# A change to a kernel

A Trainium2 kernel in Tile for eight cores. Each change is traced through the code before it is run; then its result is given, and at the end why.

## The inputs

From the reference program:

~~~python
D_MODEL = 2048
BATCH = 1
SEQ = 512
DEPTH = 1
HEAD_DIM = 64
A_HEADS = 16
A_KV_HEADS = 2
WINDOW = 128
BLOCK = 128
B_HEADS = 16
KV_RANK = 256
IDX_HEADS = 16
IDX_DIM = 64
TOPK_MAX = 256
NUM_BUCKETS = 32
MAX_DISTANCE = 128
D_FF = 5632
CONV_WIDTH = 3
EPS = 1e-6
NEG_INF = -1e30
IDX_SCALE = IDX_DIM ** -0.5 * IDX_HEADS ** -0.5
MIX_WIDTH = (A_HEADS + B_HEADS) * HEAD_DIM
A_Q = A_HEADS * HEAD_DIM
A_KV = A_KV_HEADS * HEAD_DIM
B_Q = B_HEADS * HEAD_DIM
I_Q = IDX_HEADS * IDX_DIM
IN_WIDTH = A_Q + 2 * A_KV + B_Q + KV_RANK + I_Q + IDX_DIM + IDX_HEADS
SPLIT_POINTS = (
    A_Q,
    A_Q + A_KV,
    A_Q + 2 * A_KV,
    A_Q + 2 * A_KV + B_Q,
    A_Q + 2 * A_KV + B_Q + KV_RANK,
    A_Q + 2 * A_KV + B_Q + KV_RANK + I_Q,
    A_Q + 2 * A_KV + B_Q + KV_RANK + I_Q + IDX_DIM,
)
kernel_name = "hymba_swa_dsa_convffn_adaln"
_drawn_inputs = setup_float32
def setup_float32(seed: int = 0) -> dict:
    key = jax.random.key(0)
    ks = jax.random.split(key, 20)
    f32 = jnp.float32
    nrm = lambda k, shape, s: jax.random.normal(k, shape, f32) * s
    return {
        "x": nrm(ks[0], (BATCH, SEQ, D_MODEL), 1.0),
        "c": nrm(ks[1], (BATCH, D_MODEL), 1.0),
        "w_mod": nrm(ks[2], (DEPTH, D_MODEL, 6 * D_MODEL), D_MODEL ** -0.5),
        "b_mod": nrm(ks[3], (DEPTH, 6 * D_MODEL), 0.02),
        "norm_attn": 1.0 + nrm(ks[4], (DEPTH, D_MODEL), 0.02),
        "w_in": nrm(ks[5], (DEPTH, D_MODEL, IN_WIDTH), D_MODEL ** -0.5),
        "attn_sinks": nrm(ks[6], (DEPTH, A_HEADS), 0.5),
        "kv_norm": 1.0 + nrm(ks[7], (DEPTH, KV_RANK), 0.02),
        "w_uk": nrm(ks[8], (DEPTH, B_HEADS, KV_RANK, HEAD_DIM), KV_RANK ** -0.5),
        "w_uv": nrm(ks[9], (DEPTH, B_HEADS, KV_RANK, HEAD_DIM), KV_RANK ** -0.5),
        "rel_bias": nrm(ks[10], (NUM_BUCKETS, A_HEADS + B_HEADS), 0.3),
        "w_out": nrm(ks[11], (DEPTH, MIX_WIDTH, D_MODEL), MIX_WIDTH ** -0.5),
        "norm_ffn": 1.0 + nrm(ks[12], (DEPTH, D_MODEL), 0.02),
        "w_up": nrm(ks[13], (DEPTH, D_MODEL, 2 * D_FF), D_MODEL ** -0.5),
        "conv_w": nrm(ks[14], (DEPTH, CONV_WIDTH, D_FF), CONV_WIDTH ** -0.5),
        "conv_b": nrm(ks[15], (DEPTH, D_FF), 0.02),
        "w_down": nrm(ks[16], (DEPTH, D_FF, D_MODEL), D_FF ** -0.5),
        "norm_final": 1.0 + nrm(ks[17], (D_MODEL,), 0.02),
    }
def setup_float32(seed=0):
    import zlib
    import numpy as np
    out = dict(_drawn_inputs(seed))
    spreads = {}
    factors = {'norm_attn': 5.738,
     'attn_sinks': 38.955,
     'kv_norm': 8.0,
     'norm_ffn': 4.123,
     'conv_b': 6.907,
     'norm_final': 8.224}
    for name, (base, spread) in spreads.items():
        noise = np.random.default_rng([zlib.crc32(name.encode()), seed]).standard_normal(out[name].shape)
        drawn = base * np.exp(spread * noise) if base else spread * noise
        out[name] = __import__('jax').numpy.asarray(drawn.astype(out[name].dtype))
    for name, factor in factors.items():
        out[name] = (out[name] * factor).astype(out[name].dtype)
    return out
def setup_inputs():
    return {k: jnp.asarray(v).astype(jnp.bfloat16) for k, v in setup_float32(0).items()}
~~~

## The kernel

This version passes the check below. Parts that the changes do not touch are left out, as marked.

~~~python
import math
import numpy as np
import ml_dtypes
import concourse.bass as bass
from concourse import mybir
F32 = mybir.dt.float32
F32R = mybir.dt.float32r
BF = mybir.dt.bfloat16
OP = mybir.AluOpType
AF = mybir.ActivationFunctionType
AX = mybir.AxisListType
G8 = [list(range(8))]
# ... lines 13 to 22 left out
def kernel(tc, ins, outs):
    nc = tc.nc
    pe, act, dve, pool_e, sync = nc.tensor, nc.scalar, nc.vector, nc.gpsimd, nc.sync
# ... lines 26 to 60 left out
    P = Pc.__enter__()
# ... lines 62 to 79 left out
    def psA(name, shape=(128, 512), dt=F32):
        return PS.tile(list(shape), dt, name=name, tag="A", bufs=4)
    def psB(name, shape=(128, 512), dt=F32):
        return PS.tile(list(shape), dt, name=name, tag="B", bufs=2)
    def psX(name, shape=(128, 512), dt=F32):
        return PS.tile(list(shape), dt, name=name, tag="X", bufs=2)
# ... lines 86 to 93 left out
    onesf = P.tile([128, 128], F32, name="onesf")
    mod = P.tile([128, 12], F32, name="mod")
    wuk = P.tile([128, 2, 2, 64], BF, name="wuk")
    wuv = P.tile([128, 2, 2, 64], BF, name="wuv")
    nfin = P.tile([128, 256], BF, name="nfin")
    sinkb = P.tile([128, 2], BF, name="sinkb")
# ... lines 100 to 112 left out
    snk = P.tile([128, 2], F32, name="snk")
    wukr = P.tile([128, 2, 128], F32R, name="wukr")
    mid_c = tc.sbuf_pool(name="mid", bufs=1)
    M = mid_c.__enter__()
    kia = M.tile([128, 8, 2, 64], BF, name="kia")
    qr = M.tile([128, 2, 8, 64], BF, name="qr")
    cka = M.tile([128, 8, 2, 64], F32R, name="cka")
    mka = M.tile([128, 8, 256], BF, name="mka")
    va = M.tile([128, 4, 64], BF, name="va")
    oT = [M.tile([128, 512], BF, name="oT%d" % a_) for a_ in range(2)]
    rel_t = [M.tile([128, 2, 256], F32, name="relt%d" % i, tag="relt%d" % i, bufs=1) for i in range(2)]
    junk_a, junk_d = (t_[:].rearrange("p a b -> p (a b)").bitcast(BF)[:, 0:512] for t_ in rel_t[:2])
    early_c = tc.sbuf_pool(name="early", bufs=1)
    E = early_c.__enter__()
    xs = M.tile([128, 4, 2048], BF, name="xs", tag="oga", bufs=1)
    wqi = E.tile([128, 16, 128], BF, name="wqi")
    wkw = E.tile([128, 16, 80], BF, name="wkw")
    kwh = E.tile([128, 16, 80], BF, name="kwh")
    kwl = E.tile([128, 16, 80], BF, name="kwl")
    gj = E.tile([128, 128], F32, name="gj")
    xo = E.tile([128, 16, 2, 64], BF, name="xo")
    wms = [E.tile([128, 16, 256], BF, name="wm%d" % s_) for s_ in range(2)]
    qx = E.tile([128, 16, 256], BF, name="qx")
    qih, qil = qx[:, :, 0:128], qx[:, :, 128:256]
    xT = E.tile([128, 16, 512], BF, name="xT")
    xTr = E.tile([128, 16, 512], F32R, name="xTr")
    xor_ = E.tile([128, 16, 64], F32R, name="xor_")
# ... lines 140 to 146 stand in the diff
    gs = E.tile([4, 640], BF, name="gs")
    qs = E.tile([128, 2, 8, 64], BF, name="qs")
    kf = E.tile([128, 64], F32, name="kf")
    S = E.tile([128, 256], F32, name="S")
# ... lines 151 to 158 stand in the diff
    def seg_load(dst, s_):
        sync.dma_start(out=dst, in_=wmod_v[:, :, bass.ds(pid * 256 + s_ * 2048, 256)])
    def gate(dst, src):
        pool_e.tensor_copy(out=dst, in_=src)
    def matvec(wt_, s_, ps_=psX):
        mp = ps_("mp", (128, 2, 2))
        for q in range(2):
            for k in range(16):
                pe.matmul(mp[:, q, :], lhsT=wt_[:, k, q * 128:(q + 1) * 128], rhs=csl[:, k, :], start=(k == 0), stop=(k == 15))
        tmp = P.tile([128, 2], F32, name="mvt%d" % s_)
        for q in range(2):
            i = s_ * 2 + q
            act.activation(out=tmp[:, q:q + 1], in_=mp[:, q, 0:1], func=AF.Identity, bias=vec1[:, i:i + 1])
            act.activation(out=mod[:, i:i + 1], in_=mp[:, q, 1:2], func=AF.Identity, bias=tmp[:, q:q + 1])
    def biascol(raw, lo_, n_, name, dup=False, scale=1.0):
        mp = psX("bp", (128, 2))
        for d in range(2 if dup else 1):
            for k in range(16):
                pe.matmul(mp[d * 64:d * 64 + n_, :], lhsT=raw[:, k, lo_:lo_ + n_], rhs=shl[:, k, :], start=(k == 0), stop=(k == 15))
        t0 = P.tile([128, 1], F32, name=name + "0")
        t = P.tile([128, 1], F32, name=name)
        act.activation(out=t0[:], in_=mp[:, 0:1], func=AF.Copy, scale=scale)
        act.activation(out=t[:], in_=mp[:, 1:2], func=AF.Identity, scale=scale, bias=t0[:])
# ... lines 182 to 196 stand in the diff
        for n in range(ntile):
            dve.tensor_scalar(out=dg[0:w, n, :], in0=identf[0:w, 0:w], scalar1=col[0:w, n:n + 1], scalar2=None, op0=OP.mult)
        for n in range(ntile):
            pe.matmul(bp_[:, n * w:(n + 1) * w], lhsT=onesf[0:w, :], rhs=dg[0:w, n, :], start=True, stop=True)
        t = E.tile([128, ntile * w], F32, name=name, tag="rbt%d" % ntile, bufs=1)
        act.copy(out=t[:], in_=bp_[:])
        return t
    def wftile(name, dt=F32R):
        return E.tile([128, 16, 128], dt, name=name, tag="wf", bufs=3)
# ... lines 206 to 214 left out
    seg_load(wms[1][:], 1)
    seg_load(wms[0][:], 0)
    dve.memset(stg[:], 0.0)
    dve.memset(onesf[:], 1.0)
    dve.tensor_copy(out=onesr[:], in_=onesf[:])
    cp = psB("cp", (128, 16), BF)
# ... lines 221 to 226 left out
    warm = psA("warm")
    def warmup(n_):
        for _ in range(n_):
            pe.matmul(warm[:, 0:256], lhsT=ident, rhs=cb[:], start=True, stop=True)
    vp1 = psB("vp1", (128, 32), BF)
    vec1 = P.tile([128, 32], F32, name="vec1")
    mp1 = psX("mp", (128, 2, 2))
    mp0 = psX("mp", (128, 2, 2))
    for mp_, w_ in ((mp1, wms[1]), (mp0, wms[0])):
# ... lines 236 to 240 left out
    for s_, mp_ in ((1, mp1), (0, mp0)):
        tmp = P.tile([128, 2], F32, name="mvt%d" % s_)
        dve.tensor_tensor(out=tmp[:], in0=mp_[:, :, 0], in1=vec1[:, s_ * 2:2 + s_ * 2], op=OP.add)
        dve.tensor_tensor(out=mod[:, s_ * 2:s_ * 2 + 2], in0=tmp[:], in1=mp_[:, :, 1], op=OP.add)
# ... lines 245 to 252 left out
    gate(wkw[0:1, 0, 0:1], m1s[0:1, 0:1])
    x_load(0)
    sync.dma_start(out=wkw[:], in_=win_v[:, :, 3584:3664])
# ... lines 256 to 261 left out
    for rt in range(2):
# ... lines 263 to 265 left out
    av = P.tile([128, 16], F32, name="av")
    shl = P.tile([128, 16, 2], BF, name="shl")
    avb = av[:].unsqueeze(2)
# ... lines 269 to 274 left out
    for ks in halves:
        dve.tensor_tensor(out=qif[:, ks, :], in0=wqi[:, ks, :], in1=avb[:, ks].to_broadcast([128, 8, 128]), op=OP.mult)
        act.copy(out=qih[:, ks, :], in_=qif[:, ks, :])
    for ks in halves:
# ... lines 279 to 281 left out
    def xT_block(q):
        for h_ in range(2):
# ... lines 284 to 288 left out
            ks = slice(q * 4 + h_ * 2, q * 4 + h_ * 2 + 2)
# ... lines 290 to 293 left out
        ks = slice(q * 4, q * 4 + 4)
# ... lines 295 to 309 left out
    for ks in halves:
        pool_e.tensor_tensor(out=kwf[:, ks, 0:80], in0=wkw[:, ks, :], in1=avb[:, ks].to_broadcast([128, 8, 80]), op=OP.mult)
# ... lines 312 to 316 left out
    for ks in halves:
        act.copy(out=kwh[:, ks, :], in_=kwf[:, ks, 0:80])
        pool_e.tensor_tensor(out=kwl[:, ks, :], in0=kwf[:, ks, 0:80], in1=kwh[:, ks, :], op=OP.subtract)
# ... lines 320 to 329 left out
    gr = psB("gr", (128, 128))
# ... lines 331 to 334 left out
    pool_e.tensor_tensor(out=wvs[:], in0=wva[:], in1=avb.to_broadcast([128, 16, 64]), op=OP.mult)
    wq3 = M.tile([128, 8192], BF, name="wq3", tag="oga", bufs=1)
    wckv = wq3[:, 0:4096].rearrange("p (k c) -> p k c", c=256)
    wqa = wq3[:, 4096:6144].rearrange("p (k c) -> p k c", c=128)
# ... lines 339 to 343 left out
    sync.dma_start(out=wckv, in_=win_v[:, :, 2304:2560])
    sync.dma_start(out=wqb, in_=win_v[:, :, bass.ds(pid * 128 + 1280, 128)])
    dve.tensor_copy(out=xTr[:, 0:4, :], in_=xT[:, 0:4, :])
    dve.scalar_tensor_tensor(out=gj[:], in0=gr[:], scalar=1.0, in1=identf, op0=OP.mult, op1=OP.mult, accum_out=stdo[:])
    st5 = P.tile([128, 5], F32, name="st5")
    rs5 = P.tile([128, 5], F32, name="rs5")
    dve.tensor_reduce(out=st5[:, 0:4], in_=ssqp[:], axis=AX.X, op=OP.add)
    dve.tensor_copy(out=st5[:, 4:5], in_=stdo[:])
    dve.tensor_scalar(out=st5[:], in0=st5[:], scalar1=1.0 / 2048, scalar2=1e-6, op0=OP.mult, op1=OP.add)
# ... lines 353 to 356 left out
    wkaf = wftile("wkaf")
    for k in range(16):
        act.activation(out=wkaf[:, k, :].rearrange("p (d c) -> p d c", d=2), in_=wka[:, k, :].unsqueeze(1).to_broadcast([128, 2, 64]), func=AF.Copy, scale=av[:, k:k + 1])
    stdB = rowbc(std, "stdB", 4, 128)
    rBo = rowbc(rsto, "rBo", 1, 64)
    dve.tensor_copy(out=xTr[:, 4:8, :], in_=xT[:, 4:8, :])
    for k_ in (2, 3):
        pool_e.tensor_copy(out=xTr[:, k_ * 4:k_ * 4 + 4, :], in_=xT[:, k_ * 4:k_ * 4 + 4, :])
    pool_e.tensor_copy(out=xor_[:], in_=xo[:, :, 0, :])
    qf = E.tile([128, 512], F32, name="qf", tag="pj", bufs=1)
    dve.scalar_tensor_tensor(out=qf[:], in0=stdB[:], scalar=bqi[:], in1=qip[:], op0=OP.mult, op1=OP.add)
    qsv = qs[:].rearrange("p x s (n i) -> p x n s i", n=4)
    qfv = qf[:].rearrange("p (n s i) -> p n s i", n=4, s=8)
    act.copy(out=qsv[:, 0], in_=qfv)
    gp, gp2 = psX("gp", (4, 512)), psX("gp2", (4, 128))
    pe.matmul(gp[:], lhsT=rel[:], rhs=onehs[:, 0:512], start=True, stop=True)
    pe.matmul(gp2[:], lhsT=rel[:], rhs=onehs[:, 512:640], start=True, stop=True)
    act.copy(out=gs[:, 0:512], in_=gp[:])
    act.copy(out=gs[:, 512:640], in_=gp2[:])
    kip = psB("kip", (128, 64))
# ... lines 377 to 381 left out
    dve.tensor_scalar(out=kf[:], in0=kf[:], scalar1=bki[:], scalar2=None, op0=OP.add)
    dve.tensor_copy(out=kis[:, 0, :], in_=kf[:])
    dve.tensor_tensor(out=kis[:, 1, :], in0=kf[:], in1=kis[:, 0, :], op=OP.subtract)
    dve.tensor_tensor(out=qsv[:, 1], in0=qfv, in1=qsv[:, 0], op=OP.subtract)
    with tc.collective(replica_groups=G8, shared_outs=[qr[:], kia[:]], sems=2) as cc:
        inc2 = cc.remote_dma_broadcast_einops(kia[:], kis[:], remote_sem=cc.sems[1], repeat="R p b t -> S p R b t")
# ... lines 388 to 402 stand in the diff
    sync.dma_start(out=xown[:], in_=x_v[:, :, bass.ds(pid * 256, 256)])
    sync.dma_start(out=nfin[:], in_=ins["norm_final"][bass.ds(pid * 256, 256)].unsqueeze(0).to_broadcast([128, 256]))
    for w in range(3):
        sync.dma_start(out=stg[w * 6:w * 6 + 5, :], in_=ins["conv_w"][0][w, bass.ds(pid * 704, 640)].rearrange("(j p) -> j p", p=128))
# ... lines 407 to 415 stand in the diff
        pool_e.tensor_tensor(out=wcf[rt][:], in0=wckv[:, :, rt * 128:(rt + 1) * 128], in1=avb.to_broadcast([128, 16, 128]), op=OP.mult)
    mone = P.tile([128, 2], F32, name="mone")
    mhalf = P.tile([128, 1], F32, name="mhalf")
# ... lines 419 to 424 stand in the diff
    rstB = stdB
    dve.reciprocal(out=rstB[:], in_=stdB[:])
    def proj(wf, ps_, ks=range(16), pp=None):
        pp = ps_("pp") if pp is None else pp
        for k in ks:
            pe.matmul(pp[:], lhsT=wf[:, k, :], rhs=xTr[:, k, :], start=(k == 0), stop=(k == 15))
        return pp
    kcv = kia[:].rearrange("p r b (n i) -> p b n r i", n=4)
    rel_t += [E.tile([128, 2, 256], F32, name="relx%d" % i, tag=("pj", "pk")[i], bufs=1) for i in range(2)]
    cnt = 0
    kap = None
    for rp in range(4):
        sps = [psA("sp%d" % j, (128, 2, 256)) for j in range(2)]
        for r2 in range(2):
            R = rp * 2 + r2
            for ti, (qx_, kx) in enumerate(((0, 0), (1, 0), (0, 1))):
                for g in range(2):
# ... lines 442 to 447 stand in the diff
            rt_ = rel_t[(rp % 2) * 2 + j]
            act.activation(out=rt_[:], in_=sps[j][:], func=AF.Relu)
            for r2 in range(2):
                h = (rp * 2 + r2) * 2 + j
# ... lines 452 to 454 left out
                else:
                    dve.scalar_tensor_tensor(out=a_[:], in0=rt_[:, r2, :], scalar=wt[:, h:h + 1], in1=(a_[:] if cnt else cmask[:]), op0=OP.mult, op1=OP.add)
                cnt += 1
    dve.tensor_tensor(out=S[:], in0=S[:], in1=wk[:], op=OP.add)
    for r in range(16):
        cur = S if r == 0 else wk
# ... lines 461 to 478 stand in the diff
    def proj_out(pp, b_, name, scale):
        t1 = E.tile([128, 512], F32, name=name + "1", tag="pj", bufs=1)
        t2 = E.tile([128, 512], F32, name=name + "2", tag="pk", bufs=1)
        act.copy(out=t1[:], in_=pp[:])
        pool_e.tensor_tensor(out=t2[:], in0=t1[:], in1=rstB[:], op=OP.mult)
        o = M.tile([128, 512], F32R, name=name, tag=name, bufs=1)
        act.activation(out=o[:], in_=t2[:], func=AF.Identity, bias=b_[:], scale=scale)
# ... lines 486 to 492 stand in the diff
    for rt in range(2):
        act.activation(out=kcs[:, rt, :], in_=ckt[:, rt, :], func=AF.Copy, scale=vec1[:, 30 + rt:31 + rt])
# ... lines 495 to 516 stand in the diff
    dve.tensor_reduce(out=thr[:], in_=mx, axis=AX.X, op=OP.min)
    dve.tensor_scalar(out=msk[:], in0=S[:], scalar1=thr[:], scalar2=NEG, op0=OP.is_lt, op1=OP.mult)
# ... lines 519 to 524 stand in the diff
        for n in (2 * i, 2 * i + 1):
            kb0, nk = max(n - 1, 0), (256 if n else 128)
            for j in range(2):
                o = sps[j][:, n % 2, 0:nk]
                pe.matmul(o, lhsT=qaT[j * 64:(j + 1) * 64, n * 128:(n + 1) * 128], rhs=kaT[j * 64:(j + 1) * 64, kb0 * 128:kb0 * 128 + nk], start=True, stop=False)
                pe.matmul(o, lhsT=rident, rhs=bst[:, j, 512 - nk:512], start=False, stop=True)
# ... lines 531 to 554 stand in the diff
        tpp = psX("tpA", (128, 2, 2, 128), BF)
        for j in range(2):
            for b in range(nb):
                pe.transpose(tpp[:, j, b, :], pr[:, j, b * 128:(b + 1) * 128], ident)
        pt = M.tile([128, 2, 2, 128], BF, name="ptA", tag="ptA", bufs=2)
        act.copy(out=pt[:, :, 0:nb, :], in_=tpp[:, :, 0:nb, :])
# ... lines 561 to 586 stand in the diff
    act.copy(out=vec[:], in_=vp[:])
    oga = M.tile([128, 2, 8, 512], BF, name="oga", tag="oga", bufs=1)
    early_c.__exit__(None, None, None)
    late_c = tc.sbuf_pool(name="late", bufs=1, reuse_waits="tile")
    L = late_c.__enter__()
    wua = [L.tile([128, 8, 768], BF, name="wua0")]
    actl = L.tile([128, 2, 8, 512], BF, name="actl")
    wub = [L.tile([128, 8, 640], BF, name="wub0")]
    wo = L.tile([128, 16, 256], BF, name="wo")
    wua.append(L.tile([128, 8, 768], BF, name="wua1"))
    wub.append(L.tile([128, 8, 640], BF, name="wub1"))
    wd = L.tile([128, 6, 8, 256], BF, name="wd")
    h2t = L.tile([128, 8256], BF, name="h2t")
# ... lines 600 to 602 left out
    def wus(m_, R, t_):
        return wua[m_][:, R, t_ * 128:(t_ + 1) * 128] if t_ < 6 else wub[m_][:, R, (t_ - 6) * 128:(t_ - 5) * 128]
    def wua_load(m_):
        sync.dma_start(out=wua[m_][:, :, 0:704], in_=wup_v[:, m_, :, bass.ds(pid * 704, 704)])
        sync.dma_start(out=wua[m_][:, :, 704:768], in_=wup_v[:, m_, :, bass.ds(pid * 704 + 5632 + 640, 64)])
# ... lines 608 to 613 stand in the diff
    sh2a = P.tile([128, 8, 2], F32, name="sh2a")
    m2s = P.tile([128, 2], F32, name="m2s")
    a2 = P.tile([128, 2], F32, name="a2")
    pool_e.tensor_scalar(out=a2[:], in0=mod[:, 8:10], scalar1=1.0, scalar2=None, op0=OP.add)
    pool_e.tensor_tensor(out=a2[:], in0=a2[:], in1=vec1[:, 28:30], op=OP.mult)
    pool_e.tensor_copy(out=m2s[:], in_=mod[:, 6:8])
# ... lines 620 to 622 left out
    oap = psB("oap")
    obp = psB("obp")
    sb = {}
    def b_logits(n):
        nk = (n + 1) * 128
        sb[n] = sps = [psA("sB") for j in range(2)]
        for j in range(2):
            o = sps[j][:, 0:nk]
            pe.matmul(o, lhsT=qbT[j * 64:(j + 1) * 64, n * 128:(n + 1) * 128], rhs=kBT[j * 64:(j + 1) * 64, 0:nk], start=True, stop=False)
        for j in range(2):
            pe.matmul(sps[j][:, 0:nk], lhsT=rident, rhs=bst[:, 2 + j, 512 - nk:512], start=False, stop=(n == 0))
        for j in range(2):
# ... lines 635 to 658 stand in the diff
            pt = L.tile([128, 4, 128], BF, name="ptB", tag="ptB", bufs=3)
            if j == 0:
                act.copy(out=pt[:, 0:n + 1, :], in_=tpp[:, 0:n + 1, :])
            else:
                dve.tensor_copy(out=pt[:, 0:n + 1, :], in_=tpp[:, 0:n + 1, :])
            sb["pt", n].append(pt)
    def b_pv(n):
# ... lines 666 to 696 stand in the diff
    act.copy(out=oT[1][:], in_=obp[:])
    with tc.collective(replica_groups=G8, shared_outs=[oga[:, 1]], sems=1, stream="o2") as cc:
        inc = cc.remote_dma_broadcast_einops(oga[:, 1], oT[1][:], remote_sem=cc.sems[0], repeat="R p f -> S p R f")
        cc.wait_inc(cc.sems[0], inc, acquire=[oga[:, 1]])
    shl2 = P.tile([128, 2, 8, 2], BF, name="shl2")
    s2v = sh2a[:].rearrange("p r m -> p m r")
    pool_e.tensor_copy(out=shl2[:, :, :, 0], in_=s2v)
    pool_e.tensor_tensor(out=shl2[:, :, :, 1], in0=s2v, in1=shl2[:, :, :, 0], op=OP.subtract)
    xoT = L.tile([128, 2, 512], BF, name="xoT")
    xtp = psA("xtp", (128, 2, 512), BF)
    for m_ in range(2):
        for n in range(4):
            pe.transpose(xtp[:, m_, n * 128:(n + 1) * 128], xown[:, n, m_ * 128:(m_ + 1) * 128], ident)
    act.copy(out=xoT[:], in_=xtp[:])
    mix = [psX("mix%d" % m_) for m_ in range(2)]
# ... lines 712 to 719 stand in the diff
        for t_ in range(11):
            for k in range(8):
                pe.matmul(bup[:, t_, :], lhsT=wus(m_, k, t_), rhs=shl2[:, m_, k, :], start=(k == 0), stop=(k == 7))
        t = P.tile([128, 11], F32, name="bu%d" % m_)
        act.copy(out=t[:], in_=bup[:, :, 0])
        dve.tensor_tensor(out=t[:], in0=t[:], in1=bup[:, :, 1], op=OP.add)
        return t
    x1 = L.tile([128, 2, 512], F32, name="x1")
    y1 = L.tile([128, 2, 512], BF, name="y1", tag="cnat", bufs=1)
    sq = L.tile([128, 2, 512], F32R, name="sq", tag="sq", bufs=1)
    for m_ in range(2):
        for R in range(8):
            pe.matmul(mix[m_][:], lhsT=wo[:, 8 + R, m_ * 128:(m_ + 1) * 128], rhs=oga[:, 1, R, :], start=False, stop=(R == 7))
        dve.scalar_tensor_tensor(out=x1[:, m_, :], in0=mix[m_][:], scalar=mod[:, 4 + m_:5 + m_], in1=xoT[:, m_, :], op0=OP.mult, op1=OP.add)
        act.activation(out=y1[:, m_, :], in_=x1[:, m_, :], func=AF.Copy, scale=a2[:, m_:m_ + 1])
# ... lines 735 to 737 left out
        act.activation(out=sq[:, m_, :], in_=x1[:, m_, :], func=AF.Square)
    sqr = psB("sqr", (1, 512))
# ... lines 740 to 742 left out
    act.copy(out=sqw[:], in_=sqr[:])
    sqp = psB("sqp", (128, 4))
    for n in range(4):
        pe.matmul(sqp[:, n:n + 1], lhsT=sqw[0:1, n * 128:(n + 1) * 128], rhs=onesf[0:1, 0:1], start=True, stop=True)
# ... lines 747 to 752 left out
    gate(wub[1][0:1, 0, 0:1], h2a[0:1, 1, 0, 0:1])
    wub_load(1)
# ... lines 755 to 757 left out
    actm = M.tile([128, 2, 8, 512], BF, name="actm", tag="oga", bufs=1)
    seg5 = actm[:, 1].rearrange("p r t -> p (r t)").rearrange("p (k c) -> p k c", c=256)
    seg_load(seg5, 5)
    slots = [actl[:, 0], actl[:, 1], actm[:, 0], actm[:, 1]]
# ... lines 762 to 766 left out
    def up_half(t_, m_):
        if m_ == 0:
            ups[t_] = psA("up")
# ... lines 770 to 775 left out
    dve.tensor_reduce(out=rs2t[:], in_=ssa[:].rearrange("p r n -> p n r"), axis=AX.X, op=OP.add)
    dve.tensor_scalar(out=rs2t[:], in0=rs2t[:], scalar1=1.0 / 2048, scalar2=1e-6, op0=OP.mult, op1=OP.add)
# ... lines 778 to 784 left out
    act.copy(out=rs2[:], in_=rs2p[:])
    x1t = L.tile([128, 4, 256], F32, name="x1t")
    for n2 in range(2):
# ... lines 788 to 792 left out
        act.copy(out=x1t[:, n2 * 2:n2 * 2 + 2, :], in_=xp1[:])
# ... lines 794 to 797 left out
    def biasup(lo_, hi_):
        bups = [psB("bup%d" % m_, (128, 11, 2)) for m_ in range(2)]
        for t_ in range(lo_, hi_):
# ... lines 801 to 803 left out
        sl = slice(lo_, hi_)
        act.copy(out=bu[:, sl], in_=bups[0][:, sl, 0])
        act.copy(out=but[:, sl], in_=bups[1][:, sl, 0])
        dve.tensor_tensor(out=bu[:, sl], in0=bu[:, sl], in1=bups[0][:, sl, 1], op=OP.add)
        dve.tensor_tensor(out=but[:, sl], in0=but[:, sl], in1=bups[1][:, sl, 1], op=OP.add)
        dve.tensor_tensor(out=bu[:, sl], in0=bu[:, sl], in1=but[:, sl], op=OP.add)
# ... lines 810 to 812 left out
    pool_e.tensor_tensor(out=ee[:, :, 1], in0=bu[:, 0:6], in1=vec[:, 0:6], op=OP.mult)
    pool_e.tensor_tensor(out=c2[:], in0=bu[:, 0:6], in1=vec[:, 6:12], op=OP.mult)
    pool_e.tensor_tensor(out=ee[:, :, 0], in0=ee[:, :, 1], in1=c2[:], op=OP.add)
    pool_e.tensor_tensor(out=c2[:], in0=bu[:, 0:6], in1=vec[:, 12:18], op=OP.mult)
    pool_e.tensor_tensor(out=c2[:], in0=c2[:], in1=ee[:, :, 0], op=OP.add)
    pool_e.tensor_tensor(out=c2[:], in0=c2[:], in1=vec[:, 18:24], op=OP.add)
    yp = []
    g2b = L.tile([128, 256], F32, name="g2b")
    for ji, j in enumerate(UPJ):
# ... lines 822 to 828 left out
        if ji == 2:
            matvec(seg5, 5)
            g2d = L.tile([128, 2, 128], F32, name="g2d")
            g2p = psX("g2p", (128, 256))
            for m_ in range(2):
                pool_e.tensor_scalar(out=g2d[:, m_, :], in0=identf, scalar1=mod[:, 10 + m_:11 + m_], scalar2=None, op0=OP.mult)
        if ji == 3:
            for m_ in range(2):
                pe.matmul(g2p[:, m_ * 128:(m_ + 1) * 128], lhsT=onesf[:], rhs=g2d[:, m_, :], start=True, stop=True)
            act.copy(out=g2b[:], in_=g2p[:])
            yp += [(psB if n < 2 else psX)("yp%d" % n, (128, 256)) for n in range(4)]
        if ji >= 3:
            i = ji - 3
            for R in range(8):
                for n in range(4):
                    down(UPJ[i], R, n, i == 0 and R == 0, False)
        t1 = M.tile([128, 512], F32, name="t1", tag="relt%d" % (ji % 2), bufs=1)
        dve.tensor_tensor(out=t1[:], in0=ups[j][:], in1=rs2[:], op=OP.mult)
# ... lines 847 to 853 stand in the diff
        else:
            g64 = M.tile([64, 512], F32, name="g64", tag="qbT", bufs=1)
            act.activation(out=g64[:], in_=t1[64:128, :], func=AF.Identity, bias=bu[64:128, 5:6])
        dve.scalar_tensor_tensor(out=cv[0:w_, 1:512], in0=t1[0:w_, 0:511], scalar=cw[1], in1=cv[0:w_, 1:512], op0=OP.mult, op1=OP.add)
        dve.scalar_tensor_tensor(out=cv[0:w_, 2:512], in0=t1[0:w_, 0:510], scalar=cw[0], in1=cv[0:w_, 2:512], op0=OP.mult, op1=OP.add)
        dve.tensor_tensor(out=cv[0:w_, 0:2], in0=cv[0:w_, 0:2], in1=ee[0:w_, j, :], op=OP.subtract)
        act.activation(out=cv[0:w_, :], in_=cv[0:w_, :], func=AF.Silu)
        if j < 5:
            dve.scalar_tensor_tensor(out=asd[:], in0=t2[:], scalar=bu[:, 6 + j:7 + j], in1=cv[:], op0=OP.add, op1=OP.mult)
        else:
            dve.tensor_tensor(out=asd[0:64, :], in0=cv[0:64, :], in1=g64[:], op=OP.mult)
        dst = acta[j][0:w_]
        with tc.collective(replica_groups=G8, shared_outs=[dst], sems=1, stream="u%d" % (ji % 2)) as cc:
            inc = cc.remote_dma_broadcast_einops(dst, asd[0:w_, :], remote_sem=cc.sems[0], repeat="R p f -> S p R f")
            cc.wait_inc(cc.sems[0], inc, acquire=[dst])
    x2 = L.tile([128, 4, 256], F32, name="x2", tag="sq", bufs=1)
    fj = L.tile([128, 256], F32, name="fj")
    fo = L.tile([128, 4, 129], F32, name="fo")
    fa = h2t[:].bitcast(F32).rearrange("p (n r c) -> p n r c", n=4, r=8)
    frs = P.tile([128, 4], F32, name="frs")
    def finish(n):
        f = frs[:, n:n + 1]
        dve.tensor_reduce(out=f, in_=fa[:, n, :, 128:129].rearrange("p r o -> p o r"), axis=AX.X, op=OP.add)
        pool_e.tensor_scalar(out=f, in0=f, scalar1=1.0 / 2048, scalar2=1e-6, op0=OP.mult, op1=OP.add)
        pool_e.tensor_tensor(out=f, in0=f, in1=mhalf[:], op=OP.pow)
        fs = wo[:, (n % 2) * 8:(n % 2) * 8 + 8, :]
        dve.tensor_scalar(out=fs[:, 0:4], in0=fa[:, n, 0:4, 0:128].bitcast(BF), scalar1=f, scalar2=None, op0=OP.mult)
        act.activation(out=fs[:, 4:8], in_=fa[:, n, 4:8, 0:128].bitcast(BF), func=AF.Copy, scale=f)
# ... lines 882 to 890 left out
    for n in range(4):
        dve.tensor_tensor(out=x2[:, n, :], in0=yp[n][:], in1=g2b[:], op=OP.mult)
        dve.tensor_tensor(out=x2[:, n, :], in0=x2[:, n, :], in1=x1t[:, n, :], op=OP.add)
        act.activation(out=fj[:], in_=x2[:, n, :], func=AF.Square, accum_out=fo[:, n, 128:129])
# ... lines 895 to 906 left out
~~~

## The check

Each version is built for the chip and then run in the instruction-level simulator with its race detector on. The run must end, and the outputs must be finite and agree with the reference within bounds. A version can fail by a data race, a semaphore race, a deadlock, NaN or inf, wrong values, a read of memory that it has not written, or a refusal by the build. The simulator fills memory that was never written with NaN and refuses most reads of bytes that still belong to an earlier tile. Tile gives a tile its slot at its first write; tiles of one tag take their slots in the order in which the code first writes them, while other ready work may be reordered; a deadlock over slots is found when the kernel is built. The race detector takes semaphore waits and drains, with what follows from them, as order. Queue order serves between TensorE's matmuls and transposes, except in the row-tile case below; on another engine it does not order a compute instruction's write after an earlier compute instruction's read, whatever the distance. It also counts as data races, when nothing orders them, two engines on one PSUM bank and 32-partition quadrant, reads included; two matmuls from different row tiles of one tiling mode into one bank and quadrant; and two Pool instructions in which different Q7 cores both read or both write the same 16 partitions, the cores being counted from each operand's start partition. A wait on an engine's compute instruction covers its earlier compute instructions. Most reads of SBUF or PSUM bytes last written under another tensor's name are refused, padding included.

## Change 1, to the kernel above

~~~diff
--- before.py
+++ after.py
@@ -140,7 +140,6 @@
     wka = E.tile([128, 16, 64], BF, name="wka")
     wva = E.tile([128, 16, 64], BF, name="wva")
     wvs = E.tile([128, 16, 64], BF, name="wvs")
-    vaf = E.tile([128, 2, 64], F32, name="vaf")
     vaf2 = E.tile([128, 4, 64], F32, name="vaf2")
     cmask = E.tile([128, 256], BF, name="cmask")
     onehs = E.tile([34, 640], BF, name="onehs")
@@ -151,8 +150,6 @@
     cand = E.tile([128, 128], F32, name="cand")
     wk = E.tile([128, 256], F32, name="wk")
     mx = wk[:, 0:128]
-    ckf = E.tile([128, 2, 64], F32, name="ckf")
-    cks = vaf[:]
     ssqp = P.tile([128, 4, 4], F32, name="ssqp")
     x_v = x_d.rearrange("(n p) d -> p n d", p=128)
     kvh = pid // 4
@@ -182,15 +179,18 @@
         return t
     def biasrow(raw, lo_, n_, name):
         mp = psX("br", (2, n_))
-        for k in range(16):
-            pe.matmul(mp[:], lhsT=shl[:, k, :], rhs=raw[:, k, lo_:lo_ + n_], start=(k == 0), stop=(k == 15))
-        t0 = P.tile([2, n_], F32, name=name + "0")
-        act.copy(out=t0[:], in_=mp[:])
-        mb = psX("brb", (128, n_))
-        pe.matmul(mb[:], lhsT=onesf[0:2, :], rhs=t0[:], start=True, stop=True)
-        t = P.tile([128, n_], F32, name=name)
-        act.copy(out=t[:], in_=mb[:])
-        return t
+        def part(ks):
+            for k in ks:
+                pe.matmul(mp[:], lhsT=shl[:, k, :], rhs=raw[:, k, lo_:lo_ + n_], start=(k == 0), stop=(k == 15))
+        def done():
+            t0 = P.tile([2, n_], F32, name=name + "0")
+            act.copy(out=t0[:], in_=mp[:])
+            mb = psX("brb", (128, n_))
+            pe.matmul(mb[:], lhsT=onesf[0:2, :], rhs=t0[:], start=True, stop=True)
+            t = P.tile([128, n_], F32, name=name)
+            act.copy(out=t[:], in_=mb[:])
+            return t
+        return part, done
     def rowbc(col, name, ntile, w):
         bp_ = psX("rb", (128, ntile * w))
         dg = E.tile([128, ntile, w], F32, name=name + "d", tag="rbd%d" % ntile, bufs=1)
@@ -388,15 +388,22 @@
         inc = cc.remote_dma_broadcast_einops(qr[:], qs[:], remote_sem=cc.sems[0], rearrange="R p x S t -> S p x R t")
         cc.wait_inc(cc.sems[1], inc2, acquire=[kia[:]])
         cc.wait_inc(cc.sems[0], inc, acquire=[qr[:]])
-    bwi = biasrow(wkw, 64, 16, "bwi")
+    part, done = biasrow(wkw, 64, 16, "bwi")
+    part(range(16))
+    bwi = done()
     wip = psB("wip", (128, 16))
     for k in range(16):
         for w_ in (kwh, kwl):
             pe.matmul(wip[:], lhsT=xo[:, k].rearrange("p d t -> p (d t)"), rhs=w_[:, k, 64:80], start=(k == 0 and w_ is kwh), stop=(k == 15 and w_ is kwl))
+    bck_part, bck_done = biasrow(wckv, 0, 256, "bck")
+    bck_part(range(8))
     dve.scalar_tensor_tensor(out=wt[:], in0=bwi[:], scalar=stdo, in1=wip[:], op0=OP.mult, op1=OP.add)
     gate(wq3[0:1, 4096:4097], qs[0:1, 1, 0, 0:1])
     sync.dma_start(out=wqa, in_=win_v[:, :, bass.ds(pid * 128, 128)])
     sync.dma_start(out=gscr[:, :], in_=gs[:])
+    seg_load(wms[0][:], 2)
+    seg_load(wms[1][:], 3)
+    seg_load(qx[:], 4)
     base = gscr[:, :]
     src = bass.AP(base.tensor, 0, [[1, 128], [640, 4], [1, 512]])
     sync.dma_start(out=bst[:], in_=src)
@@ -407,9 +414,6 @@
         sync.dma_start(out=stg[w * 6 + 5:w * 6 + 6, 0:64], in_=ins["conv_w"][0][w:w + 1, bass.ds(pid * 704 + 640, 64)])
     sync.dma_start(out=stg[18:23, :], in_=ins["conv_b"][0][bass.ds(pid * 704, 640)].rearrange("(j p) -> j p", p=128))
     sync.dma_start(out=stg[23:24, 0:64], in_=ins["conv_b"][0:1, bass.ds(pid * 704 + 640, 64)])
-    seg_load(wms[0][:], 2)
-    seg_load(wms[1][:], 3)
-    seg_load(qx[:], 4)
     wcf = []
     for rt in range(2):
         wcf.append(wftile("wcf%d" % rt))
@@ -419,6 +423,8 @@
     pool_e.memset(mone[:], -1.0)
     pool_e.memset(mhalf[:], -0.5)
     pool_e.tensor_copy(out=snk[:], in_=sinkb[:])
+    snkn = P.tile([128, 2], F32, name="snkn")
+    pool_e.tensor_scalar(out=snkn[:], in0=sinkb[:], scalar1=-1.0, scalar2=None, op0=OP.mult)
     pool_e.tensor_copy(out=wukr[:], in_=wuk[:].rearrange("p r h d -> p r (h d)"))
     wqbf = wftile("wqbf")
     pool_e.tensor_tensor(out=wqbf[:], in0=wqb, in1=avb.to_broadcast([128, 16, 128]), op=OP.mult)
@@ -442,6 +448,9 @@
                     for j in range(2):
                         pe.matmul(sps[j][g * 64:(g + 1) * 64, r2, :], lhsT=qr[j * 64:(j + 1) * 64, qx_, R, :],
                                   rhs=kcv[j * 64:(j + 1) * 64, kx, 2 * g:2 * g + 2], start=(ti == 0), stop=(ti == 2))
+        if rp == 0:
+            bck_part(range(8, 16))
+            bck = bck_done()
         if rp >= 1:
             kap = proj(wkaf, psB, range((rp - 1) * 5, rp * 5 + (rp == 3)), kap)
         for j in range(2):
@@ -461,18 +470,19 @@
         dve.max(out=cand[:, r * 8:(r + 1) * 8], in_=cur[:])
         if r < 15:
             dve.match_replace(out=wk[:], in_to_replace=cand[:, r * 8:(r + 1) * 8], in_values=cur[:], imm_value=-3e38)
-    bck = biasrow(wckv, 0, 256, "bck")
     ckp = psB("ckp", (64, 2, 128))
     for rt in range(2):
         for k in range(16):
             pe.matmul(ckp[:, rt, :], lhsT=xor_[:, k, :], rhs=wcf[rt][:, k, :], start=(k == 0), stop=(k == 15))
     ckn = E.tile([64, 2, 128], F32, name="ckn")
-    cks = E.tile([64, 2, 128], F32, name="cks")
     css = P.tile([64, 1], F32, name="css")
+    wqaf = wftile("wqaf")
+    for k in range(7):
+        act.activation(out=wqaf[:, k, :], in_=wqa[:, k, :], func=AF.Copy, scale=av[:, k:k + 1])
+    pool_e.tensor_tensor(out=wqaf[:, 7:16], in0=wqa[:, 7:16], in1=avb[:, 7:16].to_broadcast([128, 9, 128]), op=OP.mult)
     act.activation(out=ckn[:], in_=ckp[:], func=AF.Copy, scale=rsto[0:64, :])
-    wqaf = wftile("wqaf")
     pool_e.tensor_tensor(out=ckn[:], in0=ckn[:], in1=bck[0:64, :].rearrange("p (r c) -> p r c", r=2), op=OP.add)
-    act.activation(out=cks[:], in_=ckn[:], func=AF.Square, accum_out=css[:])
+    act.activation(out=gj[0:64, :].bitcast(BF), in_=ckn[:].rearrange("p r c -> p (r c)"), func=AF.Square, accum_out=css[:])
     pool_e.tensor_scalar(out=css[:], in0=css[:], scalar1=1.0 / 256, scalar2=1e-6, op0=OP.mult, op1=OP.add)
     pool_e.tensor_tensor(out=css[:], in0=css[:], in1=mhalf[0:64, :], op=OP.pow)
     act.activation(out=ckn[:], in_=ckn[:], func=AF.Copy, scale=css[:])
@@ -486,7 +496,16 @@
         return o
     bka = biascol(wka, 0, 64, "bka", dup=True)
     bqb = biascol(wqb, 0, 128, "bqb", scale=0.125)
+    kaT = proj_out(kap, bka, "kaT", 1.0)
     qbp = proj(wqbf, psA)
+    bva_part, bva_done = biasrow(wva, 0, 64, "bva")
+    bva_part(range(16))
+    vap = psB("vap", (128, 4, 64))
+    def va_proj(n):
+        for k in range(16):
+            pe.matmul(vap[:, n, :], lhsT=xT[:, k, n * 128:(n + 1) * 128], rhs=wvs[:, k, :], start=(k == 0), stop=(k == 15))
+    va_proj(0)
+    va_proj(1)
     ckt = psX("ckt", (128, 2, 64))
     for rt in range(2):
         pe.transpose(ckt[:, rt, :], ckn[:, rt, :], identf[0:64, 0:64])
@@ -495,22 +514,23 @@
     with tc.collective(replica_groups=G8, shared_outs=[cka[:]], sems=1, stream="c") as cc:
         inc = cc.remote_dma_broadcast_einops(cka[:], kcs[:], remote_sem=cc.sems[0], repeat="R p b t -> S p R b t")
         cc.wait_inc(cc.sems[0], inc, acquire=[cka[:]])
-    pool_e.tensor_tensor(out=wqaf[:], in0=wqa, in1=avb.to_broadcast([128, 16, 128]), op=OP.mult)
-    kaT = proj_out(kap, bka, "kaT", 1.0)
-    bva = biasrow(wva, 0, 64, "bva")
-    vap = psB("vap", (128, 4, 64))
-    for n in range(4):
-        for k in range(16):
-            pe.matmul(vap[:, n, :], lhsT=xT[:, k, n * 128:(n + 1) * 128], rhs=wvs[:, k, :], start=(k == 0), stop=(k == 15))
     qbT = proj_out(qbp, bqb, "qbT", 0.125)
+    va_proj(2)
+    va_proj(3)
+    bva = bva_done()
     for s_, w_ in ((2, wms[0][:]), (3, wms[1][:]), (4, qx[:])):
         matvec(w_, s_)
+    bqa = biascol(wqa, 0, 128, "bqa", scale=0.125)
+    qap = proj(wqaf, psA)
     for n in range(4):
         act.activation(out=vaf2[:, n, :], in_=vap[:, n, :], func=AF.Copy, scale=rst[:, n:n + 1])
     pool_e.tensor_tensor(out=va[:], in0=vaf2[:], in1=bva[:].unsqueeze(1).to_broadcast([128, 4, 64]), op=OP.add)
-    bqa = biascol(wqa, 0, 128, "bqa", scale=0.125)
-    qap = proj(wqaf, psA)
-    qaT = proj_out(qap, bqa, "qaT", 0.125)
+    dmy = P.tile([128, 1], F32, name="dmy")
+    act.activation(out=dmy[:], in_=mone[:, 0:1], func=AF.Exp)
+    ccv = cka[:].rearrange("p r b (n i) -> p b n r i", n=4)
+    cnat = E.tile([128, 2, 512], BF, name="cnat", tag="pk", bufs=1)
+    for rt in range(2):
+        act.copy(out=cnat[:, rt, :].rearrange("p (n r i) -> p n r i", n=4, r=8), in_=ccv[:, rt])
     mg = psX("mg", (128, 128))
     pe.matmul(mg[:], lhsT=swapf, rhs=cand[:, ::-1], start=True, stop=True)
     dve.tensor_tensor(out=mx, in0=cand[:], in1=mg[:], op=OP.max)
@@ -519,6 +539,22 @@
     with tc.collective(replica_groups=G8, shared_outs=[mka[:]], sems=1, stream="m") as cc:
         inc = cc.remote_dma_broadcast_einops(mka[:], msk[:], remote_sem=cc.sems[0], repeat="R (q i) f -> S (R i) q f", sizes={"q": 8, "i": 16})
         cc.wait_inc(cc.sems[0], inc, acquire=[mka[:]])
+    qat2 = E.tile([128, 512], F32, name="qat2", tag="pj", bufs=1)
+    dve.tensor_tensor(out=qat2[:], in0=qap[:], in1=rstB[:], op=OP.mult)
+    qaT = M.tile([128, 512], F32R, name="qaT", tag="qaT", bufs=1)
+    act.activation(out=qaT[:], in_=qat2[:], func=AF.Identity, bias=bqa[:], scale=0.125)
+    kBT = M.tile([128, 512], F32R, name="kBT", tag="relt0", bufs=1)
+    kbp = psX("kbp")
+    for rt in range(2):
+        pe.matmul(kbp[:], lhsT=wukr[:, rt, :], rhs=ccv[:, rt], start=(rt == 0), stop=(rt == 1))
+    act.copy(out=kBT[:], in_=kbp[:])
+    vbp = psX("vbp")
+    for n in range(4):
+        for rt in range(2):
+            pe.matmul(vbp[:, n * 128:(n + 1) * 128], lhsT=cnat[:, rt, n * 128:(n + 1) * 128], rhs=wuv[:, rt].rearrange("p h d -> p (h d)"), start=(rt == 0), stop=(rt == 1))
+    vBt = M.tile([128, 2, 4, 128], BF, name="vBt", tag="relt1", bufs=1)
+    vB = vBt[:, 0]
+    act.copy(out=vB, in_=vbp[:].rearrange("p (n d) -> p n d", n=4))
     sw = {}
     def swa_logits(i):
         sw[i] = sps = [psA("sA%d" % j, (128, 2, 256)) for j in range(2)]
@@ -531,24 +567,35 @@
     nmA = P.tile([128, 4, 2], F32, name="nmA")
     denA = P.tile([128, 4, 2], F32, name="denA")
     esA = P.tile([128, 4, 2], F32, name="esA")
-    def swa_max(n):
-        nk = 256 if n else 128
-        for j in range(2):
-            dve.tensor_reduce(out=nmA[:, n, j:j + 1], in_=sw[n // 2][j][:, n % 2, 0:nk], axis=AX.X, op=OP.max)
-    def swa_exp(n):
-        nk = 256 if n else 128
-        for j in range(2):
-            pool_e.tensor_scalar(out=nmA[:, n, j:j + 1], in0=nmA[:, n, j:j + 1], scalar1=snk[:, j:j + 1], scalar2=-1.0, op0=OP.max, op1=OP.mult)
-        pr = M.tile([128, 2, 256], BF, name="prA", tag="prA", bufs=2)
-        for j in range(2):
-            act.activation(out=pr[:, j, 0:nk], in_=sw[n // 2][j][:, n % 2, 0:nk], func=AF.Exp, bias=nmA[:, n, j:j + 1], accum_out=denA[:, n, j:j + 1])
-        for j in range(2):
-            act.activation(out=esA[:, n, j:j + 1], in_=snk[:, j:j + 1], func=AF.Exp, bias=nmA[:, n, j:j + 1])
-        pool_e.tensor_tensor(out=denA[:, n], in0=denA[:, n], in1=esA[:, n], op=OP.add)
-        pool_e.tensor_tensor(out=denA[:, n], in0=denA[:, n], in1=mone[:], op=OP.pow)
-        for j in range(2):
-            pool_e.tensor_scalar(out=pr[:, j, 0:nk], in0=pr[:, j, 0:nk], scalar1=denA[:, n, j:j + 1], scalar2=None, op0=OP.mult)
-        sw["pr", n] = pr
+    def swa_max(i):
+        n0 = 2 * i
+        for j in range(2):
+            if i == 0:
+                for n in range(2):
+                    dve.tensor_reduce(out=nmA[:, n, j:j + 1], in_=sw[0][j][:, n, 0:(256 if n else 128)], axis=AX.X, op=OP.max, negate=True)
+            else:
+                dve.tensor_reduce(out=nmA[:, 2:4, j], in_=sw[1][j][:], axis=AX.X, op=OP.max, negate=True)
+        v = nmA[:, n0:n0 + 2]
+        dve.tensor_tensor(out=v, in0=v, in1=snkn[:].unsqueeze(1).to_broadcast([128, 2, 2]), op=OP.min)
+        dve.tensor_tensor(out=esA[:, n0:n0 + 2], in0=v, in1=snk[:].unsqueeze(1).to_broadcast([128, 2, 2]), op=OP.add)
+    def swa_exp(i):
+        n0 = 2 * i
+        for n in (n0, n0 + 1):
+            nk = 256 if n else 128
+            sw["pr", n] = pr = M.tile([128, 2, 256], BF, name="prA", tag="prA", bufs=4)
+            for j in range(2):
+                act.activation(out=pr[:, j, 0:nk], in_=sw[i][j][:, n % 2, 0:nk], func=AF.Exp, bias=nmA[:, n, j:j + 1], accum_out=denA[:, n, j:j + 1])
+        act.activation(out=esA[:, n0:n0 + 2], in_=esA[:, n0:n0 + 2], func=AF.Exp)
+    def swa_norm(i):
+        n0 = 2 * i
+        v = denA[:, n0:n0 + 2]
+        dve.tensor_tensor(out=v, in0=v, in1=esA[:, n0:n0 + 2], op=OP.add)
+        dve.reciprocal(out=v, in_=v)
+        for n in (n0, n0 + 1):
+            nk = 256 if n else 128
+            pr = sw["pr", n]
+            for j in range(2):
+                dve.tensor_scalar(out=pr[:, j, 0:nk], in0=pr[:, j, 0:nk], scalar1=denA[:, n, j:j + 1], scalar2=None, op0=OP.mult)
     def swa_pv(n):
         kb0, nb = max(n - 1, 0), (2 if n else 1)
         pr = sw["pr", n]
@@ -561,26 +608,6 @@
         for j in range(2):
             for b in range(nb):
                 pe.matmul(oap[j * 64:(j + 1) * 64, n * 128:(n + 1) * 128], lhsT=va[:, kb0 + b, :], rhs=pt[:, j, b, :], start=(b == 0), stop=(b == nb - 1))
-    swa_logits(0)
-    swa_logits(1)
-    for n in range(4):
-        swa_max(n)
-    ccv = cka[:].rearrange("p r b (n i) -> p b n r i", n=4)
-    kBT = M.tile([128, 512], F32R, name="kBT", tag="relt0", bufs=1)
-    kbp = psX("kbp")
-    for rt in range(2):
-        pe.matmul(kbp[:], lhsT=wukr[:, rt, :], rhs=ccv[:, rt], start=(rt == 0), stop=(rt == 1))
-    act.copy(out=kBT[:], in_=kbp[:])
-    vbp = psX("vbp")
-    cnat = E.tile([128, 2, 512], BF, name="cnat", tag="pj", bufs=1)
-    for rt in range(2):
-        act.copy(out=cnat[:, rt, :].rearrange("p (n r i) -> p n r i", n=4, r=8), in_=ccv[:, rt])
-    for n in range(4):
-        for rt in range(2):
-            pe.matmul(vbp[:, n * 128:(n + 1) * 128], lhsT=cnat[:, rt, n * 128:(n + 1) * 128], rhs=wuv[:, rt].rearrange("p h d -> p (h d)"), start=(rt == 0), stop=(rt == 1))
-    vBt = M.tile([128, 2, 4, 128], BF, name="vBt", tag="relt1", bufs=1)
-    vB = vBt[:, 0]
-    act.copy(out=vB, in_=vbp[:].rearrange("p (n d) -> p n d", n=4))
     vp = psX("vp", (128, 24), BF)
     pe.transpose(vp[:], stg[:], ident[0:24, 0:24])
     vec = P.tile([128, 24], F32, name="vec")
@@ -608,6 +635,7 @@
     def wub_load(m_):
         sync.dma_start(out=wub[m_][:], in_=wup_v[:, m_, :, bass.ds(pid * 704 + 5632, 640)])
     wua_load(0)
+    wub_load(0)
     gate(wo[0:1, 0, 0:1], mka[0:1, 0, 0:1])
     sync.dma_start(out=wo[:], in_=ins["w_out"][0].rearrange("(k p) c -> p k c", p=128)[:, :, bass.ds(pid * 256, 256)])
     wua_load(1)
@@ -635,24 +663,29 @@
             for g in range((nk + 255) // 256 if n else 0):
                 wd_ = min(256, nk - g * 256)
                 pe.matmul(sps[j][:, g * 256:g * 256 + wd_], lhsT=ident, rhs=mka[:, g * 4 + n, 0:wd_], start=False, stop=(g * 256 + wd_ == nk))
-    def b_soft(n):
+    def b_max(n):
+        sb["nm", n] = []
+        for j in range(2):
+            nm = P.tile([128, 1], F32, name="nmB", tag="nmB", bufs=8)
+            dve.tensor_reduce(out=nm[:], in_=sb[n][j][:, 0:(n + 1) * 128], axis=AX.X, op=OP.max, negate=True)
+            sb["nm", n].append(nm)
+    def b_exp(n):
         nk = (n + 1) * 128
-        nms, dens, prs = [], [], []
-        for j in range(2):
-            nms.append(P.tile([128, 1], F32, name="nmB", tag="nmB", bufs=4))
-            dve.tensor_reduce(out=nms[j][:], in_=sb[n][j][:, 0:nk], axis=AX.X, op=OP.max, negate=True)
-        for j in range(2):
-            dens.append(P.tile([128, 1], F32, name="denB", tag="denB", bufs=4))
-            prs.append(L.tile([128, 512], BF, name="prB", tag="prB", bufs=4))
-            act.activation(out=prs[j][:, 0:nk], in_=sb[n][j][:, 0:nk], func=AF.Exp, bias=nms[j][:], accum_out=dens[j][:])
-        for j in range(2):
-            dve.reciprocal(out=dens[j][:], in_=dens[j][:])
-            dve.tensor_scalar(out=prs[j][:, 0:nk], in0=prs[j][:, 0:nk], scalar1=dens[j][:], scalar2=None, op0=OP.mult)
-        sb["pr", n] = prs
+        sb["pr", n] = []
+        for j in range(2):
+            den = P.tile([128, 1], F32, name="denB", tag="denB", bufs=8)
+            pr = L.tile([128, 512], BF, name="prB", tag="prB", bufs=4)
+            act.activation(out=pr[:, 0:nk], in_=sb[n][j][:, 0:nk], func=AF.Exp, bias=sb["nm", n][j][:], accum_out=den[:])
+            sb["pr", n].append((pr, den))
+    def b_norm(n):
+        nk = (n + 1) * 128
+        for pr, den in sb["pr", n]:
+            dve.reciprocal(out=den[:], in_=den[:])
+            dve.tensor_scalar(out=pr[:, 0:nk], in0=pr[:, 0:nk], scalar1=den[:], scalar2=None, op0=OP.mult)
     def b_tp(n):
         sb["pt", n] = []
         for j in range(2):
-            pr = sb["pr", n][j]
+            pr = sb["pr", n][j][0]
             tpp = psX("tpB", (128, 4, 128), BF)
             for b in range(n + 1):
                 pe.transpose(tpp[:, b, :], pr[:, b * 128:(b + 1) * 128], ident)
@@ -666,31 +699,43 @@
         for j in range(2):
             for b in range(n + 1):
                 pe.matmul(obp[j * 64:(j + 1) * 64, n * 128:(n + 1) * 128], lhsT=vB[:, b, j * 64:(j + 1) * 64], rhs=sb["pt", n][j][:, b, :], start=(b == 0), stop=(b == n))
+    b_logits(0)
+    swa_logits(0)
+    b_max(0)
+    swa_max(0)
+    b_exp(0)
     swa_exp(0)
+    swa_logits(1)
+    b_norm(0)
+    swa_max(1)
+    swa_norm(0)
+    b_logits(3)
+    b_max(3)
+    b_exp(3)
     swa_exp(1)
-    b_logits(0)
+    b_tp(0)
+    b_norm(3)
+    swa_norm(1)
     swa_pv(0)
-    swa_exp(2)
-    b_soft(0)
     swa_pv(1)
-    swa_exp(3)
-    b_logits(3)
+    b_logits(2)
+    b_pv(0)
+    b_tp(3)
+    b_max(2)
+    b_exp(2)
     swa_pv(2)
-    b_soft(3)
     swa_pv(3)
     act.copy(out=oT[0][:], in_=oap[:])
     with tc.collective(replica_groups=G8, shared_outs=[oga[:, 0]], sems=1, stream="o") as cc:
         inc = cc.remote_dma_broadcast_einops(oga[:, 0], oT[0][:], remote_sem=cc.sems[0], repeat="R p f -> S p R f")
         cc.wait_inc(cc.sems[0], inc, acquire=[oga[:, 0]])
-    b_tp(0)
-    b_logits(2)
-    b_pv(0)
-    b_soft(2)
-    b_tp(3)
     b_logits(1)
     b_pv(3)
-    b_soft(1)
+    b_norm(2)
+    b_max(1)
+    b_exp(1)
     b_tp(2)
+    b_norm(1)
     b_pv(2)
     b_tp(1)
     b_pv(1)
@@ -712,8 +757,6 @@
     for m_ in range(2):
         for R in range(8):
             pe.matmul(mix[m_][:], lhsT=wo[:, R, m_ * 128:(m_ + 1) * 128], rhs=oga[:, 0, R, :], start=(R == 0), stop=False)
-    gate(wub[0][0:1, 0, 0:1], oga[0:1, 1, 0, 0:1])
-    wub_load(0)
     UPJ = [5, 0, 1, 2, 3, 4]
     def biasup(m_):
         bup = psB("bup", (128, 11, 2))
@@ -847,7 +890,7 @@
         cw = [vec[0:w_, i * 6 + j:i * 6 + j + 1] for i in range(3)]
         cv = M.tile([128, 512], F32, name="cv", tag=("qaT", "kaT")[ji % 2], bufs=1)
         act.activation(out=cv[0:w_, :], in_=t1[0:w_, :], func=AF.Identity, scale=cw[2], bias=c2[0:w_, j:j + 1])
-        asd = M.tile([128, 512], BF, name="asd", tag="prA", bufs=2)
+        asd = M.tile([128, 512], BF, name="asd", tag="prA", bufs=4)
         if j < 5:
             t2 = M.tile([128, 512], F32, name="t2", tag="qbT", bufs=1)
             dve.tensor_tensor(out=t2[:], in0=ups[j + 6][:], in1=rs2[:], op=OP.mult)
~~~

### Trace

1. Hunks in order.
 - `vaf`, `ckf` and the first `cks` leave E.
 - `biasrow` becomes `part`/`done`, one X bank for `br` and one for `brb`.
 - `bck` is split: k 0-7 before the loop, k 8-15 in `rp == 0`.
 - The three `seg_load`s for segments 2, 3, 4 move ahead of the `bst` load.
 - `snkn` (P) is added.
 - `wqaf` is written earlier, k 0-6 by act and k 7-15 by Pool; the squares go into `gj`.
 - `kaT` moves earlier; `bva` and `vap` are interleaved with `ckt`; `bqa` and `qap` move up.
 - `dmy` is added; `cnat` moves to tag `pk`; `qat2` takes `pj`; kBT and vBt move up.
 - SWA softmax works in pairs; `prA` bufs go 2 to 4.
 - `wub_load(0)` moves up and its gate goes.
 - `b_soft` splits into max/exp/norm, with `nmB`/`denB` bufs 4 to 8; the schedule is new; `asd` has bufs 4.

2. Space. M gains two `prA` slots: 2 x 1024 = 2048 B. E loses `vaf` 512, `ckf` 512 and `cks` [64,2,128] F32 1024 = 2048 B. The early phase is level apart from P: 8 extra [128,1] slots plus `snkn` and `dmy`, about 320 B if padded to 32 B. In the late phase the printed M tiles come to about 47616 B and the printed L tiles to about 139408 B, together 187024 of about 212992. P and some tiles are partly unseen, so no full total can be formed; printed P tiles are mostly 0.5 to 1 KiB each.

3. X banks (2). Does the held `br` of `bck` starve anyone? Between `bck_part(range(8))` and `bck_done()` the printed tiles are `sp` (A), and `kap` starts only at rp=1 (B). `brb` takes the second X bank. Then `bva`: `br` is held while `ckt` takes the other; `brb` waits for `ckt`, which the act copies into `kcs` free and which do not need `bva`. The `mp` tiles of `matvec` come after `bva_done()`. No cycle arises.

4. Accumulation of `bck`: k=0 has start, k=15 has stop, and the matmuls between go to other banks. A `first_mm` clears only its own bank and quadrants, as the Trainium skill's PSUM page states, so the partial sum stays. `gate(wq3[0:1, 4096:4097], ...)` writes element 4096; `wckv` is 0:4096, so its late reads are untouched.

5. B banks. `wip` is freed by `wt`; `kap` and `ckp` hold two. `vap` needs one: `act.copy(out=t1[:], in_=pp[:])` of `kaT` now stands before it, and `ckn` frees `ckp`. Later `oap` (first write in `swa_pv(0)`) and `obp` (`b_pv(0)`) follow `vap`'s four reads, in the order of the calls.

6. Tag `wf`, 3 slots: `wkaf`, `wcf0`, `wcf1`, then `wqbf`, `wqaf`. `wqbf` can take `wkaf`'s slot after the rp=3 part of `proj`. `wqaf` needs a `wcf` slot, freed by the `ckp` matmuls, which stand before its first write. Act stalls there, but the `ckp` matmuls need no later act work. Shapes: `avb[:, 7:16]` is [128,9,1] against `[128, 9, 128]`, and k 0-6 plus 7-15 covers 16.

7. `gj[0:64, :].bitcast(BF)`: 128 F32 give 256 BF, matching `ckn` as [64,256]. The accumulation goes to F32 `css`, and the junk is never read. The older DVE write of `gj` belongs to the same tile and is tracked.

8. Tags `pj`/`pk`: kaT1/kaT2, qbT1/qbT2, then `cnat` (pk) and `qat2` (pj). Each prior reader is an earlier act, Pool or DVE instruction. Both sizes are 2048 B. Both are consumed before `early_c.__exit__`: `cnat` by `vbp`, `qat2` by `qaT`. `cnat` waits for `cka`, whose sender needs `kcs`, earlier on act on every core.

9. SWA arithmetic. `negate=True` gives -max; min with `snkn` gives -max(max, sink). `esA` = that plus `snk`, then exp. `denA + esA`, reciprocal, multiply: equal to the old form. For i=0, n=0 only 0:128 is reduced. For i=1 the whole tile is reduced, and n=2 and n=3 both wrote 256 columns. No unwritten column is read.

10. Could act and DVE meet on an `sA` bank? The exp of n=0 needs `nmA` after the min over the whole pair, which follows all the reduces on both banks. In B, `bias=sb["nm", n][j]` orders each exp after the reduce of its own bank.

11. A banks (4). b0 takes 2 and swa0 2. `swa_logits(1)` needs b0's, freed by `b_exp(0)`, before it. `b_logits(3)` needs swa0's, freed by `swa_exp(0)`. `b_logits(2)` needs swa1's or b3's, freed by `swa_exp(1)` or `b_exp(3)`. `b_logits(1)` takes the remaining pair. All releases are earlier calls.

12. SBUF slots in that schedule.
 - `prB` 4: n=0 and 3 fill it; `b_exp(2)` needs `b_tp(0)`, done before; `b_exp(1)` needs `b_tp(3)`, done before.
 - `ptB` 3: `b_tp(0)` takes 2; `b_pv(0)` precedes `b_tp(3)`; `b_pv(3)` precedes `b_tp(2)`; `b_pv(2)` precedes `b_tp(1)`.
 - `nmB`/`denB`: 8 uses, 8 slots. `prA`: 4 uses, 4 slots.
 - Each norm precedes its transpose: `b_norm(3)` before `b_tp(3)`, `b_norm(2)` before `b_tp(2)`, `b_norm(1)` before `b_tp(1)`. For n=0, `b_norm(0)` stands long before.

13. X in the schedule: every `tpA`/`tpB` is evacuated by the copy right after it. `oap` groups start and finish per (j, n), so starts never fall inside an open group of the bank.

14. `wub_load(0)`: does dropping the gate remove a needed wait? The gate only wrote one element after `oga[:, 1]`. Bytes from the early pool are guarded by `reuse_waits="tile"`; their readers, such as the matvecs, stand earlier and need no later sync DMA. The load covers all [128,8,640], so no byte of another name is read.

15. `seg_load` order: `wms` and `qx` were last read by the matvecs of segments 0, 1 and the `qih`/`qil` products, ahead in code. `bst` still follows the `gscr` store.

16. `asd` with bufs 4 on streams `u0`/`u1`: ji=2 no longer waits for the ji=0 send through its slot. Could the increments then mix? Each collective still carries its own `wait_inc` on its stream before the next of that stream. How peers signal ready is not printed, and the slot was never the order between cores.

17. Weighing. No fault was found. The riskiest new access is the early remote-independent `wub[0]` load over early bytes, closed by `reuse_waits="tile"`; next is the reuse of A banks, closed by `b_exp(0)` and `swa_exp(0)` standing before the new logits. Remaining doubt lies in the unseen P total and the stream handling. The forecast is that the version passes.

Verdict before the run: it passes the check (chance of passing: 82 in 100).

### Result

The version passed the check.

## Why change 1 passed

A near version deadlocked:

~~~text
concourse.bass_interp.DeadlockException: Deadlock detected!
Tile tpA_1567 (needed by I-1568, InstMatmult from kernel.py::609) is waiting for a slot of tag 'X' of pool 'ps' (bufs=2); all of that tag's slots are held by tpB_1549, tpB_1553.
Tile prA_1542 (needed by I-1543, InstActivation from kernel.py::591) is waiting for a slot of tag 'prA' (without tag= or offset=, a tile's tag is its name) of pool 'mid' (bufs=2); all of that tag's slots are held by prA_1491, prA_1494.
If the tiles on a line above must be live at the same time, raise bufs= for their tag or give some of them another tag.
[cut]
~~~

From that version to this one (the hunks that bear on the fault; 4 others are left out):

~~~diff
--- before.py
+++ after.py
@@ -587,5 +583,5 @@
         for n in (n0, n0 + 1):
             nk = 256 if n else 128
-            sw["pr", n] = pr = M.tile([128, 2, 256], BF, name="prA", tag="prA", bufs=2)
+            sw["pr", n] = pr = M.tile([128, 2, 256], BF, name="prA", tag="prA", bufs=4)
             for j in range(2):
                 act.activation(out=pr[:, j, 0:nk], in_=sw[i][j][:, n % 2, 0:nk], func=AF.Exp, bias=nmA[:, n, j:j + 1], accum_out=denA[:, n, j:j + 1])
@@ -895,5 +891,5 @@
         cv = M.tile([128, 512], F32, name="cv", tag=("qaT", "kaT")[ji % 2], bufs=1)
         act.activation(out=cv[0:w_, :], in_=t1[0:w_, :], func=AF.Identity, scale=cw[2], bias=c2[0:w_, j:j + 1])
-        asd = M.tile([128, 512], BF, name="asd", tag="prA", bufs=2)
+        asd = M.tile([128, 512], BF, name="asd", tag="prA", bufs=4)
         if j < 5:
             t2 = M.tile([128, 512], F32, name="t2", tag="qbT", bufs=1)
~~~

In the new code `swa_exp(1)`, which now covers n=2 and n=3, stands ahead of `swa_pv(0)`. Each `swa_exp(i)` writes two `prA` tiles, and each is last read by the transposes in its own `swa_pv(n)`. Four `prA` tiles are therefore live at once. `name="prA", tag="prA", bufs=4` gives each a slot.

The near version had `bufs=2`. Its message shows both slots held (prA_1491, prA_1494) while prA_1542, needed by an activation, waits. The holders go free only after `swa_pv(0)` and `swa_pv(1)`. The transpose there needs tpA_1567, but tag `X` (bufs=2) is full of tpB_1549 and tpB_1553. These belong to `b_tp(0)`, which the code places between `swa_exp(1)` and `swa_pv(0)`. Likely their evacuating copies stand behind the blocked exp work; the cut message does not show that edge.

Before the change, the order `swa_exp(0)`, `swa_exp(1)`, `swa_pv(0)`, `swa_exp(2)` worked on single n and kept at most two tiles live, so two slots were enough.

The deciding rule comes from the message: a tile waits until a slot of its tag is free. Removing `vaf`, `ckf` and `cks` (512 + 512 + 1024 B) from E offsets the two new 1024 B slots in M. No run shown tells whether four slots fit without that.

On a chip. No chip run of this version is shown, and a pass in the simulator leaves that open.

The trace in hindsight. The forecast was right. Step 12 decided it ("`prA`: 4 uses, 4 slots"), but it never said that `swa_exp(1)` before `swa_pv(0)` makes all four live together, and step 17 ranked `wub[0]` and the A banks as riskier.

Step 2 is false in "printed P tiles are mostly 0.5 to 1 KiB each": `mod` is 48 B, `snk` 8 B, `av` 64 B, `ssqp` 64 B, and most others are equally small.

Steps 14 and 16 leaned on the unprinted working of `reuse_waits="tile"` and of peer readiness. The pass settles the space total and the slot order for the build.

To carry over. When a softmax stage is moved ahead of the transposes that consume its tiles, count the tiles of its tag that are live before the first consumer, and compare that with `bufs`, together with the PSUM slots that the consumer needs.
